# A change to a kernel

A Trainium2 kernel in raw Bass. Each change is traced through the code before it is run; then its result is given, and at the end why.

## The inputs

From the reference program:

~~~python
D_MODEL = 1024
BATCH = 1
SEQ = 512
DEPTH = 2
N_MIXERS = 2
N_SSD_LAYERS = (DEPTH + 1) // 2
N_DSA_LAYERS = DEPTH // 2
EPS = 1e-6
SSD_EXPAND = 2
SSD_D_INNER = SSD_EXPAND * D_MODEL
SSD_HEAD_DIM = 64
SSD_HEADS = SSD_D_INNER // SSD_HEAD_DIM
SSD_GROUPS = 8
SSD_HEADS_PER_GROUP = SSD_HEADS // SSD_GROUPS
SSD_STATE = 128
SSD_CONV = 4
SSD_CHUNK = 128
SSD_GN = SSD_GROUPS * SSD_STATE
SSD_CONV_DIM = SSD_D_INNER + 2 * SSD_GN
SSD_PROJ = SSD_D_INNER + SSD_CONV_DIM + SSD_HEADS
ATT_HEADS = 16
ATT_KV_HEADS = 4
ATT_Q_PER_KV = ATT_HEADS // ATT_KV_HEADS
ATT_HEAD_DIM = 64
IDX_HEADS = 8
IDX_HEAD_DIM = 64
TOPK_MAX = 256
Q_BLOCK = 128
DSA_Q_END = ATT_HEADS * ATT_HEAD_DIM
DSA_K_END = DSA_Q_END + ATT_KV_HEADS * ATT_HEAD_DIM
DSA_V_END = DSA_K_END + ATT_KV_HEADS * ATT_HEAD_DIM
DSA_QI_END = DSA_V_END + IDX_HEADS * IDX_HEAD_DIM
DSA_KI_END = DSA_QI_END + IDX_HEAD_DIM
DSA_PROJ = DSA_KI_END + IDX_HEADS
MOE_GROUPS = 4
MOE_EXPERTS_PER_GROUP = 4
MOE_TOPK = 2
~~~

The reference program's inputs, by name, type and shape:

~~~text
x: float32 [1, 512, 1024]
c: float32 [1, 1024]
ada_w: float32 [2, 1024, 6144]
ada_b: float32 [2, 6144]
norm_mix: float32 [2, 1024]
norm_ffn: float32 [2, 1024]
ssd_w_in: float32 [1, 1024, 6176]
ssd_conv_w: float32 [1, 4, 4096]
ssd_conv_b: float32 [1, 4096]
ssd_dt_bias: float32 [1, 32]
ssd_a_log: float32 [1, 32]
ssd_d: float32 [1, 32]
ssd_norm: float32 [1, 2048]
ssd_w_out: float32 [1, 2048, 1024]
dsa_w_in: float32 [1, 1024, 2120]
dsa_q_norm: float32 [1, 64]
dsa_k_norm: float32 [1, 64]
dsa_w_out: float32 [1, 1024, 1024]
moe_w_group: float32 [2, 1024, 4]
moe_b_group: float32 [2, 4]
moe_w_expert: float32 [2, 1024, 16]
moe_b_expert: float32 [2, 16]
moe_w1: float32 [2, 16, 1024, 256]
moe_w3: float32 [2, 16, 1024, 256]
moe_w2: float32 [2, 16, 256, 1024]
~~~

## The kernel

This version passes the check below. Parts that the changes do not touch are left out, as marked.

~~~python
from contextlib import ExitStack
import numpy as np
import concourse.bass as bass
from concourse import mybir
F32 = mybir.dt.float32
I32 = mybir.dt.int32
ALU = mybir.AluOpType
ACT = mybir.ActivationFunctionType
AX = mybir.AxisListType
P = 128
D = 1024
SEQ = 512
NT = SEQ // P
KD = D // P
# ... lines 15 to 17 left out
DI = 2048
G = 8
HEADS = 32
HD = 64
NS = 128
GC = DI // G
JH = HEADS // G
OFF_Z, OFF_X, OFF_B, OFF_C, OFF_DT = 0, DI, 2 * DI, 2 * DI + G * NS, 2 * DI + 2 * G * NS
CT = DI // P
CONV_TILES = (DI + 2 * G * NS) // P
# ... lines 28 to 36 left out
NE = NG * EG
# ... lines 38 to 40 left out
OVER = 2 * SEQ // (HALF + 1)
# ... lines 42 to 52 left out
BY_LAYER = ("pe_t", "t_ev0", "t_ev1", "pe_h", "a_mt", "d_hid", "pe_ht", "a_ht", "pe_o", "d_yo",
            *(f"y_stored_{i}" for i in range(2)), *(f"exp13_{s}" for s in range(6)), *(f"exp2_{s}" for s in range(6)))
# ... lines 55 to 61 stand in the diff
}
CREDIT = ("pe_df", "pe_st", "pe_yt", "d_bt", "a_ex", "a_yn", "a_ye", "d_skip", "d_cb", "d_w", "d_y", "d_st", "d_mu",
          "d_ad", "p_y")
def build(nc, t):
    with ExitStack() as ctx:
        def sb(name, shape, dt=F32):
            return ctx.enter_context(nc.sbuf_tensor(name, shape, dt))
        sems = {}
        def sem(name):
            if name.split(".")[0] not in BY_LAYER:
                name = name.split(".")[0]
            name = SECOND_LIFE.get(name, (name, 0))[0]
            if name not in sems:
                sems[name] = ctx.enter_context(nc.semaphore(name.replace(".", "_l")))
            return sems[name]
        def count(name, value):
            base, _, use = name.partition(".")
            if use and base in BY_LAYER:
                value = value + SECOND_LIFE.get(name, (name, 0))[1]
            elif use:
                value = value + (int(use) - (base == "x_up")) * PER_USE[base]
            return value + (base in CREDIT)
        def due(value):
            return not isinstance(value, int) or value > 0
# ... lines 86 to 95 left out
            return NP - 3 + ob // 2 + 1 if ob < 6 else NP + ob - 6 + 1
# ... lines 97 to 102 stand in the diff
        bank = [ctx.enter_context(nc.psum_tensor(f"bank{i}", [P, 512], F32)) for i in range(8)]
        xn_dram = [nc.dram_tensor(f"xn_rows{l}", (SEQ, D), F32, kind="Internal").ap() for l in range(2)]
        y_dram = nc.dram_tensor("slot_rows", (NB * P, D), F32, kind="Internal").ap()
        x = sb("x_res", [P, NT, D])
        xn = sb("xn", [P, NT, D])
# ... lines 108 to 114 stand in the diff
        fold = sb("fold", [P, 32])
        iota = sb("iota", [P, P])
        iota_b = sb("iota_b", [P, NB])
        row64 = sb("row64", [P, NE])
        over_base = sb("over_base", [P, NE])
# ... lines 120 to 122 left out
        cond = sb("cond", [P, KD])
        modcol = sb("modcol", [P, 12, KD])
        adab = sb("adab", [P, 12, KD])
        normw = sb("normw", [P, 4, KD])
        acol = sb("acol", [P, 4, KD])
# ... lines 128 to 151 left out
        hT = hT_flat.rearrange("p (k t) -> p k t", k=KD)
        cv = Carve()
        yT = cv(CT, SEQ)
        zs = [cv(NT, GC) for _ in range(2)]
        upad_at = cv.at
        upad = [cv(516) for _ in range(2)]
        cacc = [cv(SEQ) for _ in range(2)]
        th = [cv(SEQ) for _ in range(2)]
# ... lines 160 to 176 stand in the diff
        mv = Carve()
        xg = [mv(D) for _ in range(2)]
        xgT = [mv(KD, P) for _ in range(2)]
# ... lines 180 to 184 left out
        gatebc = mv(D)
# ... lines 186 to 195 left out
        tot, over, cumi, base2 = (mv(NE) for _ in range(4))
        past = mv(NT, NE)
        first, slf, rowf, blk = (mv(2, NT) for _ in range(4))
# ... lines 199 to 238 left out
        w2s = [s.rearrange("p (k n) -> p k n", k=2) for s in down_parts]
# ... lines 240 to 245 stand in the diff
        wqi = wts[:, 4096:8192].rearrange("p (k f) -> p k f", k=KD)
        wo_dsa = ada_buf.rearrange("p (c n) -> p c n", c=KD)
        w_in = t["ssd_w_in"][0].rearrange("(p k) n -> p k n", k=KD)
        ada_d = t["ada_w"].rearrange("l (p k) (j n) -> l j p k n", k=KD, j=6)
        dsa_in = t["dsa_w_in"][0].rearrange("(p k) n -> p k n", k=KD)
        def bc(ap, n):
            return ap.unsqueeze(2).broadcast_to([ap.shape[0], ap.shape[1], n])
        def rep(ap, n):
            return ap.unsqueeze(1).broadcast_to([ap.shape[0], n, ap.shape[1]])
# ... lines 255 to 263 left out
        def _(sp):
            def load_ada(i, buf, s):
                sp.dma_start(buf, ada_d[i // 6, i % 6]).then_inc(s, 16)
            def load_group(g, par):
                s = sem(f"group_w{par}")
                for dst, col, n in ((0, OFF_X, GC), (GC, OFF_B, NS), (GC + NS, OFF_C, NS), (GC + 2 * NS, OFF_Z, GC)):
                    sp.dma_start(gw[par][:, :, dst:dst + n], w_in[:, :, bass.DynSlice(g * n + col, n)]).then_inc(s, 16)
            sp.dma_start(x[:], t["x"][0].rearrange("(t p) d -> p t d", p=P)).then_inc(sem("x_in"), 16)
            for n in range(2):
                for q in range(4):
                    sp.dma_start(ada[n][:, 2 * q:2 * q + 2], ada_d[0, n][:, 2 * q:2 * q + 2]).then_inc(sem(f"ada_first{n}{q}"), 16)
            load_group(0, 0)
            load_group(1, 1)
            sp.wait_ge(sem("pe_ada"), 1)
            load_ada(2, ada[0], sem("ada_in"))
            def ssd_loads(g, par, last):
# ... lines 280 to 282 left out
                sp.wait_ge(sem("pe_ad"), g + 1)
# ... lines 284 to 294 left out
            for g in range(G):
# ... lines 296 to 303 left out
                if g == 0:
                    for n in range(0, OVER * P, SEQ):
                        rows = min(SEQ, OVER * P - n)
# ... lines 307 to 374 left out
        def _(pool):
            credit(pool, [n for n in CREDIT if n[0] == "p" and n[1] == "_"])
            def mask(tile, inside, fill, op, step):
                pool.memset(tile[:], inside)
                pool.drain()
                pool.affine_select(out=tile[:], in_=tile[:], compare_op=op, fill=fill, base=0,
# ... lines 381 to 387 stand in the diff
            pool.iota(iota[:], pattern=[[1, P]], base=0, channel_multiplier=0, allow_small_or_imprecise_dtypes=True)
# ... lines 389 to 398 left out
            def norm(i):
                pool.wait_ge(sem(f"n_sq.{i}"), count(f"n_sq.{i}", NT))
                pool.tensor_scalar(rstd[:, i], ssq[:, i], 1.0 / D, EPS, ALU.mult, ALU.add)
                pool.drain()
                pool.tensor_tensor(rstd[:, i], rstd[:, i], expo[:, 0:NT], ALU.pow).then_inc(sem(f"n_rs.{i}"), 1)
            norm(0)
            def params(gn, par):
# ... lines 406 to 429 stand in the diff
                        pool.wait_ge(sem("pe_st"), count("pe_st", g * (NT - 1) + j))
                    pool.tensor_tensor(xd.rearrange("p (h d) -> p h d", d=HD), xdt.rearrange("p (h d) -> p h d", d=HD),
                                       bc(dte[:, j, bass.DynSlice(g * JH, JH)], HD), ALU.mult).then_inc(sem("p_xd"), 1)
# ... lines 433 to 436 left out
                pool.tensor_tensor(yb, yb, zs[par][:, j], ALU.mult).then_inc(sem("p_y"), 1)
# ... lines 438 to 440 left out
                pool.tensor_tensor(yrs, yrs, expo[:, 0:1], ALU.pow).then_inc(sem("p_rs"), 1)
# ... lines 442 to 453 stand in the diff
            group(G - 2, 0, False)
            group(G - 1, 1, True)
            def moe(l):
                norm(1 + 2 * l)
# ... lines 458 to 460 left out
                def gather(b):
                    if due(2 * (b - 1)):
                        pool.wait_ge(sem(f"pe_t.{l}"), count(f"pe_t.{l}", 2 * (b - 1)))
                    pool.indirect_dma_start(xg[b % 2], None, xn_dram[l],
                                            bass.IndirectOffsetOnAxis(ap=idx[:, b:b + 1], axis=0)).then_inc(sem(f"gath{l}_{b % 2}"), 16)
# ... lines 466 to 494 left out
        def _(pe):
# ... lines 496 to 513 stand in the diff
            def gate(i, banks):
                for k in range(KD):
                    last = pe.matmul(bank[banks[k // 4]][:, (k % 4) * P:(k % 4 + 1) * P],
                                     modcol[:, 3 * i + 2, k:k + 1].broadcast_to([P, P]), ident[:], start=True, stop=True)
# ... lines 518 to 524 left out
            def narrow_sum(n, out, parts, cols):
                pe.wait_ge(sem("a_parts"), n)
                width = cols.stop - cols.start
                for tt in range(NT):
                    last = pe.matmul(out[:, tt * width:(tt + 1) * width], parts[:, tt * P:(tt + 1) * P], fold[:, cols],
# ... lines 530 to 545 stand in the diff
            def project_x(gn, par, j):
                n = gn * NT + j
# ... lines 548 to 552 left out
            def project_z(gn, par, j):
# ... lines 554 to 556 left out
                for k in range(KD):
                    last = mm(bank[2][:, 0:GC], hT[:, k, j * P:(j + 1) * P],
                              gw[par][:, k, 2 * GC:], k, KD)
                last.then_inc(sem("pe_z"), 1)
            def scan_in(g, par, j):
# ... lines 562 to 569 stand in the diff
                if due(g * (NT - 1) + j):
                    pe.wait_ge(sem("d_bt"), count("d_bt", g * (NT - 1) + j))
                for i in range(3 if j < NT - 1 else 2):
# ... lines 573 to 589 stand in the diff
                    pe.wait_ge(sem("d_y"), count("d_y", m))
# ... lines 591 to 599 left out
                if j < NT - 1:
                    pe.wait_ge(sem("p_xd"), g * (NT - 1) + j + 1)
                    pe.wait_ge(sem("d_bt"), count("d_bt", g * (NT - 1) + j + 1))
# ... lines 603 to 612 stand in the diff
            pe.wait_ge(sem("group_w0"), 64)
# ... lines 614 to 618 left out
            pe.matmul(bank[4][:, 0:P], upto[:], aa.rearrange("p c h -> p (c h)"), start=True, stop=True)
# ... lines 620 to 632 stand in the diff
                        project_x(g + 1, 1 - par, j)
                    elif j == 0:
# ... lines 635 to 652 stand in the diff
            def project(c, tt):
                for hh in range(2):
                    last = mm(bank[2 * tt + hh][:], yT[:, c, tt * P:(tt + 1) * P],
                              wo_ssd[(c // 2) % 2][:, c % 2, hh * 512:(hh + 1) * 512], c, CT)
# ... lines 657 to 669 left out
            def moe(l):
# ... lines 671 to 676 left out
                narrow_sum(2 + 2 * l, bank[4], rt_parts, slice(0, NG + NE)).then_inc(sem(f"pe_rt.{l}"), 1)
# ... lines 678 to 680 left out
                pe.matmul(bank[5][:, NT * NE:2 * NT * NE], ones[:], m2, start=True, stop=True).then_inc(sem(f"pe_rank.{l}"), 1)
# ... lines 682 to 685 left out
                def turn_rows(b):
                    par = b % 2
                    pe.wait_ge(sem(f"gath{l}_{par}"), 16 * (b // 2) + 16)
# ... lines 689 to 767 left out
                for first_ob in range(0, OVER, 5):
                    with filled(pe, filling, first_ob):
                        for ob in range(first_ob, first_ob + 5):
                            with filled(pe, filling, ob):
# ... lines 772 to 777 left out
                                        turn_rows(NP + ob + 2)
# ... lines 779 to 786 stand in the diff
            hT_ready(2)
# ... lines 788 to 790 left out
            for j in range(5):
# ... lines 792 to 797 left out
                if j == 1:
                    narrow_sum(3, bank[2], wi_parts, slice(32 - IH, 32)).then_inc(sem("pe_wi"), 1)
            pe.wait_ge(sem("a_qi"), 5)
            def index(tt):
# ... lines 802 to 804 left out
                for h in range(IH):
# ... lines 806 to 808 left out
                    rows = slice((h % 2) * HD, (h % 2 + 1) * HD)
# ... lines 810 to 844 left out
            def scores(u):
                tt, kv = u // 4, u % 4
                w = (tt + 1) * P
                for i in range(4):
                    h = 4 * kv + i
                    rows = slice((h % 2) * HD, (h % 2 + 1) * HD)
# ... lines 851 to 915 left out
        def _(act):
            credit(act, [n for n in CREDIT if n[0] == "a"])
            def copy(out, in_):
                return act.activation(out, in_, ACT.Copy)
            def squares(i):
                for tt in range(NT):
                    if i > 0:
                        act.wait_ge(sem("x_up"), (i - 1) * NT + tt + 1)
                    act.activation(xn[:, tt], x[:, tt], ACT.Square, accum_out=ssq[:, i, tt:tt + 1]).then_inc(sem(f"n_sq.{i}"), 1)
            def norm(i):
# ... lines 926 to 949 stand in the diff
            norm(0)
            parts_out(1, dt_parts, bank[5])
            act.wait_ge(sem("d_v"), 1)
            act.activation(s2, s2, ACT.Exp)
            act.activation(alog, alog, ACT.Exp).then_inc(sem("a_dt"), 1)
            def conv_in(gn, par, j):
                n = gn * NT + j
                if j == 0:
                    act.wait_ge(sem("p_gp"), gn + 1)
# ... lines 959 to 962 left out
                act.activation(cacc[j % 2], bank[j % 2][:], ACT.Identity, bias=gp[par][:, j, 4:5],
                               scale=gp[par][:, j, 3:4]).then_inc(sem("a_xe"), 1)
# ... lines 965 to 968 left out
            def z_tanh(gn, j):
# ... lines 970 to 973 left out
                act.activation(zt, bank[2][:, 0:GC], ACT.Tanh, scale=0.5).then_inc(sem("a_zt"), 1)
# ... lines 975 to 977 left out
            act.wait_ge(sem("d_cs"), 1)
            act.activation(ea, acs, ACT.Exp)
# ... lines 980 to 985 stand in the diff
            for j in range(2, NT):
# ... lines 987 to 1003 stand in the diff
                    act.activation(yn, yb, ACT.Square, scale=0.5 * GC ** -0.5, accum_out=yss).then_inc(sem("a_sq"), 1)
                    if not last:
                        z_tanh(g + 1, j)
# ... lines 1007 to 1024 stand in the diff
                act.wait_ge(sem(f"x_up.{i}"), count(f"x_up.{i}", NT))
# ... lines 1026 to 1032 left out
                act.wait_ge(sem(f"n_xn.{i}"), count(f"n_xn.{i}", NT))
                act.dma_start(xn_dram[l].rearrange("(t p) d -> p t d", p=P), xn[:]).then_inc(sem(f"xn_stored.{l}"), 16)
# ... lines 1035 to 1037 left out
                act.activation(gsh, gsh, ACT.Exp).then_inc(sem(f"a_r.{l}"), 1)
                act.wait_ge(sem(f"d_e.{l}"), count(f"d_e.{l}", 1))
                act.activation(g2, g2, ACT.Exp).then_inc(sem(f"a_r.{l}"), 1)
                def turned(b):
# ... lines 1042 to 1045 left out
                    for k in range(4):
                        act.activation(xgT[par][:, 4 + k, :], bank[1][:, k * P:(k + 1) * P], ACT.Identity,
                                       bias=modcol[:, 3 * i, 4 + k:5 + k], scale=acol[:, i, 4 + k:5 + k])
                    act.drain().then_inc(sem(f"t_ev1.{l}"), 1)
                def gate_tanh(b):
# ... lines 1051 to 1054 left out
                    act.activation(mth, bank[2 + par][:, 0:FH], ACT.Tanh, scale=0.5).then_inc(sem(f"a_mt.{l}"), 1)
                def hidden_turned(b):
# ... lines 1057 to 1059 left out
                    copy(hidT.rearrange("p a b -> p (a b)"), bank[4][:, 0:2 * P]).then_inc(sem(f"a_ht.{l}"), 1)
# ... lines 1061 to 1108 left out
            def turned_qk(tt):
                for gi in (0, 1, 2):
# ... lines 1111 to 1113 left out
                    act.activation(dst, bank[6 + n % 2][:].rearrange("p (a b) -> p a b", b=P), ACT.Copy,
                                   scale=qkw[:, gi // 2:gi // 2 + 1]).then_inc(sem("qk_ev"), 1)
# ... lines 1116 to 1147 left out
            def rinv_out(u):
# ... lines 1149 to 1152 left out
                copy(rbc, bank[4 + n % 2][:]).then_inc(sem("a_pt"), 1)
# ... lines 1154 to 1163 left out
        def _(dve):
# ... lines 1165 to 1168 left out
            def ts_(out, a, s1_, s2_, op0, op1=ALU.bypass):
                if s2_ is None:
                    dve.tensor_scalar(out, a, s1_, None, op0)
                else:
                    dve.tensor_scalar(out, a, s1_, s2_, op0, op1)
                dve.drain()
# ... lines 1175 to 1179 left out
            def ada_sum(buf, chunks, out=None):
                for k in chunks:
                    if k == 0:
                        ins = dve.tensor_scalar(buf[:, 0], buf[:, 0], cond[:, 0:1], None, ALU.mult)
                    else:
                        ins = stt(out if k == KD - 1 and out is not None else buf[:, 0], buf[:, k], cond[:, k:k + 1],
                                  buf[:, 0], ALU.mult, ALU.add)
# ... lines 1187 to 1194 stand in the diff
                    dve.tensor_scalar(xn[:, tt], x[:, tt], rstd[:, i, tt:tt + 1], None, ALU.mult).then_inc(sem(f"n_xn.{i}"), 1)
                if i == 0:
                    first_pieces()
                dve.drain()
                stt(acol[:, i], modcol[:, 3 * i + 1], 1.0, normw[:, i], ALU.add, ALU.mult).then_inc(sem(f"n_col.{i}"), 1)
# ... lines 1200 to 1206 stand in the diff
                    dve.wait_ge(sem(f"pe_gate.{i}"), count(f"pe_gate.{i}", hh + 1))
# ... lines 1208 to 1232 stand in the diff
            ts_(s3, s1, -1.0, None, ALU.mult)
            dve.tensor_tensor(s2, s1, s3, ALU.min).then_inc(sem("d_v"), 1)
            ts_(s1, s1, 0.0, None, ALU.max)
# ... lines 1236 to 1248 left out
            stt(aa, dt, -1.0, rep(alog, NT), ALU.mult, ALU.mult).then_inc(sem("d_a"), 1)
            dve.wait_ge(sem("pe_cs"), 1)
# ... lines 1251 to 1256 left out
            dve.drain().then_inc(sem("d_cs"), 1)
            dve.wait_ge(sem("a_dec"), 1)
            dve.drain().then_inc(sem("d_dt"), 1)
            def conv(gn, par, j):
                n = gn * NT + j
                dve.wait_ge(sem("a_xe"), n + 1)
                for k in range(3):
                    ins = stt(cacc[j % 2], upad[j % 2][:, k:k + SEQ], gp[par][:, j, k:k + 1], cacc[j % 2], ALU.mult, ALU.add)
                    if k < 2:
                        dve.drain()
                ins.then_inc(sem("d_cv"), 1)
# ... lines 1268 to 1271 left out
            def z_silu(gn, par, j):
                n = gn * NT + j
                dve.wait_ge(sem("a_zt"), n + 1)
                stt(zs[par][:, j], zt, 1.0, bank[2][:, 0:GC], ALU.add, ALU.mult).then_inc(sem("d_zs"), 1)
            for j in range(NT):
                conv(0, 0, j)
                z_silu(0, 0, j)
# ... lines 1279 to 1285 stand in the diff
                    dve.wait_ge(sem("pe_xt"), m + 1)
                    dve.tensor_tensor(heads(xdt), heads(bank[3][:, 0:GC]), bc(dt[:, j, hs], HD), ALU.mult).then_inc(sem("d_xdt"), 1)
                    if due(m):
                        dve.wait_ge(sem("p_y"), count("p_y", m))
                    dve.tensor_tensor(heads(skip), heads(bank[3][:, 0:GC]), bc(dsk[:, hs], HD), ALU.mult).then_inc(sem("d_skip"), 1)
# ... lines 1291 to 1295 left out
                    dve.tensor_tensor(cbm, bank[5][:, 0:P], upto[:], ALU.mult).then_inc(sem("d_cb"), 1)
# ... lines 1297 to 1302 stand in the diff
                    if j == 0:
                        dve.tensor_copy(yb, bank[6][:, 0:GC]).then_inc(sem("d_y"), 1)
                    else:
                        dve.tensor_tensor(heads(yb), heads(bank[6][:, GC:2 * GC]), bc(ea[:, j, hs], HD), ALU.mult)
                        dve.drain()
                        dve.tensor_tensor(yb, yb, bank[6][:, 0:GC], ALU.add).then_inc(sem("d_y"), 1)
                    if j == 0:
                        dve.wait_ge(sem("pe_st"), count("pe_st", g * (NT - 1) + j + 1))
                        dve.tensor_copy(state, bank[7][:, 0:GC]).then_inc(sem("d_st"), 1)
                    elif j < NT - 1:
# ... lines 1313 to 1315 left out
                        dve.tensor_tensor(state, state, bank[7][:, 0:GC], ALU.add).then_inc(sem("d_st"), 1)
                    if not last:
                        conv(g + 1, 1 - par, j)
                        z_silu(g + 1, 1 - par, j)
# ... lines 1320 to 1340 stand in the diff
                ada_sum(ada[0], range(KD), late_sum[n]).then_inc(sem("d_late"), 1)
            for tt in range(NT):
                dve.wait_ge(sem("pe_wo"), CT // 2 - 2 + tt + 1)
# ... lines 1344 to 1347 left out
                dve.tensor_tensor(x[:, tt], x[:, tt], xn[:, tt], ALU.add).then_inc(sem("x_up.1"), 1)
            def onehot(dst, vals, mx):
# ... lines 1350 to 1353 left out
                tt_(dst, cand, bc(g3, 4), ALU.is_equal)
            def moe(l):
# ... lines 1356 to 1363 stand in the diff
                dve.wait_ge(sem(f"rt_in.{l}"), count(f"rt_in.{l}", 80))
                tt_(lg, bank[4][:, 0:80].rearrange("p (t e) -> p t e", e=20), rep(rtb, NT), ALU.add)
                onehot(goh, lg[:, :, 0:NG], mx1)
                dve.tensor_tensor(gsh, lg[:, :, 0:NG], bc(mx1, 4), ALU.subtract).then_inc(sem(f"d_g.{l}"), 1)
                by_group = [P, NT, NG, EG]
                group = goh.unsqueeze(3).broadcast_to(by_group)
# ... lines 1370 to 1545 left out
            def mask_scores(u):
# ... lines 1547 to 1550 left out
                for i in range(4):
                    dve.wait_ge(sem("pe_s"), 4 * u + i + 1)
                    dve.tensor_tensor_reduce(out=Sm[u % 2][:, i, 0:w], in0=bank[i][:, 0:w], in1=sel[:, tt, 0:w],
                                             scale=HD ** -0.5, scalar=-3e38, op0=ALU.add, op1=ALU.max,
# ... lines 1555 to 1567 left out
            def output(tt, hh):
# ... lines 1569 to 1572 left out
                ins = dve.tensor_tensor(x[:, tt, half], x[:, tt, half], xo[hh], ALU.add)
# ... lines 1574 to 1606 left out
~~~

## The check

Each version is built for the chip and then run in the instruction-level simulator with its race detector on. The run must end, and the outputs must be finite and agree with the reference within bounds. A version can fail by a data race, a semaphore race, a deadlock, NaN or inf, wrong values, a read of memory that it has not written, or a refusal by the build. The simulator fills memory that was never written with NaN and refuses most reads of bytes that still belong to an earlier tile.

## Change 1, to the kernel above

~~~diff
--- before.py
+++ after.py
@@ -55,7 +55,7 @@
 SECOND_LIFE = {
     **{f"exp13_{s}.1": (f"ada_first0{s}", 16) for s in range(4)}, "exp13_4.1": ("ada_first10", 16), "exp13_5.1": ("ada_first11", 16),
     "exp2_0.1": ("group_w0", 16 * G * 2), "exp2_1.1": ("group_w1", 16 * G * 2), "exp2_2.1": ("wo_in0", 64), "exp2_3.1": ("wo_in1", 64),
-    "exp2_4.1": ("ada_first12", 16), "exp2_5.1": ("ada_first13", 16), "y_stored_0.1": ("c_in", 16), "y_stored_1.1": ("par_in", 160),
+    "exp2_4.1": ("ada_first12", 16), "exp2_5.1": ("ada_first13", 16), "y_stored_0.1": ("c_in", 64), "y_stored_1.1": ("par_in", 112),
     "pe_t.1": ("pe_x", G * NT), "t_ev0.1": ("d_cv", G * NT), "t_ev1.1": ("a_xe", G * NT), "pe_h.1": ("pe_y", G * NT),
     "a_mt.1": ("a_th", G * NT), "d_hid.1": ("d_zs", G * NT), "pe_ht.1": ("pe_xt", G * NT), "a_ht.1": ("a_zt", G * NT),
     "pe_o.1": ("pe_cb", G * NT), "d_yo.1": ("d_xdt", G * NT),
@@ -97,6 +97,8 @@
         def over_use(ob):
             s = over_slot(ob)
             return sum(1 for p in range(NP) if p % 3 == s // 2) + sum(1 for o in range(ob) if over_slot(o) == s)
+        def norm_bank(i, k):
+            return bank[k % 2] if i > 0 else bank[k % 6]
         def credit(eng, names):
             for name in names:
                 eng.sem_inc(sem(name), 1)
@@ -108,7 +110,6 @@
         wts = sb("wts", [P, 4 * EXPERT_SLOT])
         ident = sb("ident", [P, P])
         upto = sb("upto", [P, P])
-        after = sb("after", [P, P])
         before = sb("before", [P, P])
         causal = sb("causal", [P, P])
         ones = sb("ones", [P, P])
@@ -160,17 +161,21 @@
         xdt, skip, xd, yb, yn, zt, state = (cv(GC) for _ in range(7))
         decay, wmat = cv(JH, P), cv(JH, P)
         btok, cbm = cv(P), cv(P)
-        tria = [cv(JH, P) for _ in range(2)]
+        falls = cv(JH, P)
         dtw = xd.rearrange("p (k h) -> p k h", h=HEADS)
         s1, s2 = (v.rearrange("p (t h) -> p t h", h=HEADS) for v in (btok, cbm))
         dt, aa, acs, ea, dte, s3 = (cv(NT, HEADS) for _ in range(6))
         dtb, alog, dsk = cv(HEADS), cv(HEADS), cv(HEADS)
         dt_parts = cacc[1]
         prow, brow = th[0][:, 0:P], th[1][:, 0:P]
+        ada_col = cv(KD)
         cwT = cv(5, CONV_TILES)
         nwT = cv(CT)
         gp = [cv(4, 5) for _ in range(2)]
         gn_w = [cv(2) for _ in range(2)]
+        gacs = [cv(NT, JH) for _ in range(2)]
+        acsT = cv(P)
+        gsel = [cv(NT, JH) for _ in range(2)]
         yss, yrs = cv(1), cv(1)
         gatebc0 = zs[0].rearrange("p a b -> p (a b)")
         xbcT = [xn_flat[:, i * 2048:(i + 1) * 2048].rearrange("p (a b) -> p a b", b=SEQ) for i in range(2)]
@@ -240,6 +245,8 @@
         gw = [s.rearrange("p (k f) -> p k f", k=KD) for s in slot[0:2]]
         wo_ssd = [hT_flat[:, i * 2048:(i + 1) * 2048].rearrange("p (c n) -> p c n", c=2) for i in range(2)]
         ada = [ada_buf.rearrange("p (k n) -> p k n", k=KD), yT.rearrange("p c t -> p (c t)").rearrange("p (k n) -> p k n", k=KD)]
+        small_rows = zs[1].rearrange("p a b -> p (a b)")[0:16, :]
+        ada_pick = cv(GC)
         late_sum = [zs[1].rearrange("p a b -> p (a b)"), work[:, upad_at:upad_at + D]]
         wq = [ada_buf[:, i * 4096:(i + 1) * 4096].rearrange("p (k f) -> p k f", k=KD) for i in range(2)]
         wkv = wts[:, 0:4096].rearrange("p (k f) -> p k f", k=KD)
@@ -381,7 +388,6 @@
                                    pattern=[[-step, P]], channel_multiplier=step)
             mask(ident, 0.0, 1.0, ALU.not_equal, 1)
             mask(upto, 1.0, 0.0, ALU.is_ge, -1)
-            mask(after, 1.0, 0.0, ALU.is_gt, 1)
             mask(before, 1.0, 0.0, ALU.is_gt, -1)
             mask(causal, 0.0, NEG, ALU.is_ge, 1)
             pool.memset(ones[:], 1.0)
@@ -406,24 +412,21 @@
                 pool.tensor_copy(gp[par][:, 0:2, :], cwT[:, :, bass.DynSlice(gn * 2, 2)].rearrange("p a c -> p c a"))
                 pool.tensor_copy(gp[par][:, 2:3, :], cwT[:, :, bass.DynSlice(gn + CT, 1)].rearrange("p a c -> p c a"))
                 pool.tensor_copy(gp[par][:, 3:4, :], cwT[:, :, bass.DynSlice(gn + CT + G, 1)].rearrange("p a c -> p c a"))
+                pool.drain().then_inc(sem("p_gp"), 1)
+            def norm_weights(gn, par):
                 pool.tensor_copy(gn_w[par], nwT[:, bass.DynSlice(gn * 2, 2)])
-                pool.drain().then_inc(sem("p_gp"), 1)
-            def triangle(g, j, m):
-                if due(m - 1):
-                    pool.wait_ge(sem("pe_df"), count("pe_df", m - 1))
-                pool.tensor_tensor(tria[j % 2], rep(upto[:], JH), bc(aa[:, j, bass.DynSlice(g * JH, JH)], P),
-                                   ALU.mult).then_inc(sem("p_tri"), 1)
+                pool.drain()
+            def group_sums(gn, par):
+                pool.tensor_copy(gsel[par], ident[:].rearrange("p (c h) -> p c h", h=HEADS)[:, :, bass.DynSlice(gn * JH, JH)])
+                pool.tensor_copy(gacs[par], acs[:, :, bass.DynSlice(gn * JH, JH)])
+                pool.drain().then_inc(sem("p_gacs"), 1)
             pool.wait_ge(sem("d_par"), 1)
             params(0, 0)
+            norm_weights(0, 0)
             pool.wait_ge(sem("d_dt"), 1)
-            triangle(0, 0, 0)
+            group_sums(0, 0)
             def step(g, j, par, last):
                 m = g * NT + j
-                if not (last and j == NT - 1):
-                    if j < NT - 1:
-                        triangle(g, j + 1, m + 1)
-                    else:
-                        triangle(g + 1, 0, m + 1)
                 if j < NT - 1:
                     pool.wait_ge(sem("d_xdt"), m + 1)
                     if due(g * (NT - 1) + j):
@@ -442,12 +445,15 @@
             def group(g, par, last):
                 if not last:
                     if due(g * NT):
-                        pool.wait_ge(sem("a_ye"), count("a_ye", g * NT))
-                    if due(g * NT):
                         pool.wait_ge(sem("d_mu"), count("d_mu", g * NT))
                     params(g + 1, 1 - par)
                 for j in range(NT):
                     step(g, j, par, last)
+                    if j == 2 and not last:
+                        if due(g * NT):
+                            pool.wait_ge(sem("a_ye"), count("a_ye", g * NT))
+                        norm_weights(g + 1, 1 - par)
+                        group_sums(g + 1, 1 - par)
             with pool.Fori(0, G // 2 - 1) as i:
                 group(i * 2, 0, False)
                 group(i * 2 + 1, 1, False)
@@ -496,18 +502,32 @@
             credit(pe, [n for n in CREDIT if n[:2] == "pe"])
             def mm(out, lhsT, rhs, k, n):
                 return pe.matmul(out, lhsT, rhs, start=(k == 0), stop=(k == n - 1))
-            def ada_columns(rows, at=0):
+            def ada_total(rows, at):
+                for q in range(4):
+                    quarter = slice(32 * q, 32 * q + 32)
+                    last = pe.matmul(bank[7][quarter, at:at + GC], ones[:, 0:32], rows[:, q * GC:(q + 1) * GC], start=True, stop=True)
+                return last
+            def ada_product(n, buf):
                 for k in range(KD):
-                    last = pe.matmul(bank[7][:, GC + at + k:GC + at + k + 1], rows[:, k:D:KD], ones[:, 0:1], start=True, stop=True)
-                return last
+                    if k % 2 == 0:
+                        pe.wait_ge(sem(f"ada_first{n}{k // 2}"), 16)
+                    for q in range(4):
+                        quarter = slice(32 * q, 32 * q + 32)
+                        last = mm(bank[7][quarter, n * GC:(n + 1) * GC], cond[:, k:k + 1].broadcast_to([P, 32]),
+                                  buf[:, k, q * GC:(q + 1) * GC], k, KD)
+                last.then_inc(sem("pe_ada"), 1)
+            def turn_x(i, chunks):
+                for k in chunks:
+                    if i > 0 and k >= 2:
+                        pe.wait_ge(sem(f"n_ev{k % 2}.{i}"), count(f"n_ev{k % 2}.{i}", k // 2))
+                    if i == 0 and k >= 6:
+                        pe.wait_ge(sem(f"n_ev{k % 2}.{i}"), 1)
+                    for tt in range(NT):
+                        last = pe.transpose(norm_bank(i, k)[:, tt * P:(tt + 1) * P], xn[:, tt, k:D:KD], ident[:])
+                    last.then_inc(sem(f"n_tr.{i}"), 1)
             def norm(i):
                 pe.wait_ge(sem(f"n_xn.{i}"), count(f"n_xn.{i}", NT))
-                for k in range(KD):
-                    if k >= 2:
-                        pe.wait_ge(sem(f"n_ev{k % 2}.{i}"), count(f"n_ev{k % 2}.{i}", k // 2))
-                    for tt in range(NT):
-                        last = pe.transpose(bank[k % 2][:, tt * P:(tt + 1) * P], xn[:, tt, k:D:KD], ident[:])
-                    last.then_inc(sem(f"n_tr.{i}"), 1)
+                turn_x(i, range(KD))
             def hT_ready(i):
                 pe.wait_ge(sem(f"n_ev0.{i}"), count(f"n_ev0.{i}", KD // 2))
                 pe.wait_ge(sem(f"n_ev1.{i}"), count(f"n_ev1.{i}", KD // 2))
@@ -530,16 +550,21 @@
                                      start=True, stop=True)
                 return last
             pe.wait_ge(sem("consts"), 1)
-            pe.wait_ge(sem("par_in"), 160)
-            pe.transpose(bank[2][:, 0:P], prow, ident[:])
-            pe.transpose(bank[2][:, P:P + CONV_TILES + CT], brow[0:CONV_TILES + CT, :],
+            pe.wait_ge(sem("c_in"), 64)
+            for k in range(KD):
+                last = pe.transpose(bank[6][:, 16 * k:16 * k + 16], small_rows[:, k:D:KD], ident[0:16, 0:16])
+            last.then_inc(sem("pe_par"), 1)
+            pe.wait_ge(sem("a_c"), 1)
+            pe.wait_ge(sem("d_cond"), 1)
+            ada_product(0, ada[0])
+            pe.wait_ge(sem("n_xn.0"), NT)
+            turn_x(0, range(6))
+            ada_product(1, ada[1])
+            turn_x(0, (6, 7))
+            pe.wait_ge(sem("par_in"), 112)
+            pe.transpose(bank[6][:, P:2 * P], prow, ident[:])
+            pe.transpose(bank[6][:, 2 * P:2 * P + CONV_TILES + CT], brow[0:CONV_TILES + CT, :],
                          ident[0:CONV_TILES + CT, 0:CONV_TILES + CT]).then_inc(sem("pe_par"), 1)
-            pe.wait_ge(sem("d_first"), 1)
-            ada_columns(ada[0][:, 0]).then_inc(sem("pe_ada"), 1)
-            pe.wait_ge(sem("d_first"), 2)
-            pe.wait_ge(sem("d_ada"), 1)
-            ada_columns(ada[1][:, 0]).then_inc(sem("pe_ada"), 1)
-            norm(0)
             hT_ready(0)
             narrow(bank[5], dtw)
             narrow_sum(1, bank[3], dt_parts, slice(0, HEADS)).then_inc(sem("pe_dt"), 1)
@@ -562,8 +587,6 @@
                 m = g * NT + j
                 if j == 0:
                     pe.wait_ge(sem("d_mu"), count("d_mu", g * NT + NT))
-                    if due(g):
-                        pe.wait_ge(sem("d_ad"), count("d_ad", g))
                 cols = slice(j * P, (j + 1) * P)
                 if due(m):
                     pe.wait_ge(sem("d_skip"), count("d_skip", m))
@@ -573,17 +596,19 @@
                     last = pe.transpose(bank[3][:, i * P:(i + 1) * P], xbcT[par][:, i, cols], ident[:])
                 last.then_inc(sem("pe_xt"), 1)
                 if due(m):
+                    pe.wait_ge(sem("a_ex"), count("a_ex", m))
+                if due(m - 1):
+                    pe.wait_ge(sem("a_ye"), count("a_ye", m - 1))
+                if j == 0:
+                    pe.wait_ge(sem("p_gacs"), g + 1)
+                for h in range(JH):
+                    last = pe.matmul(bank[4][:, h * P:(h + 1) * P], gsel[par][:, j, h:h + 1].broadcast_to([P, P]),
+                                     acsT, start=True, stop=True)
+                last.then_inc(sem("pe_df"), 1)
+                if due(m):
                     pe.wait_ge(sem("d_cb"), count("d_cb", m))
                 pe.matmul(bank[5][:, 0:P], xbcT[par][:, 2, cols], xbcT[par][:, 3, cols], start=True, stop=True
                           ).then_inc(sem("pe_cb"), 1)
-                pe.wait_ge(sem("p_tri"), m + 1)
-                if due(m):
-                    pe.wait_ge(sem("a_ex"), count("a_ex", m))
-                turned_ys = m if j == 0 else m - 1
-                if due(turned_ys):
-                    pe.wait_ge(sem("a_ye"), count("a_ye", turned_ys))
-                pe.matmul(bank[4][:], after[:], tria[j % 2].rearrange("p h l -> p (h l)"), start=True, stop=True
-                          ).then_inc(sem("pe_df"), 1)
             def scan_out(g, par, j):
                 m = g * NT + j
                 if due(m):
@@ -603,10 +628,10 @@
                     if due(g * (NT - 1) + j):
                         pe.wait_ge(sem("d_st"), count("d_st", g * (NT - 1) + j))
                     pe.matmul(bank[7][:, 0:GC], btok, xd, start=True, stop=True).then_inc(sem("pe_st"), 1)
-            def turn_y(g, j):
+            def turn_y(g, j, over=True):
                 m = g * NT + j
                 pe.wait_ge(sem("a_yn"), count("a_yn", m + 1))
-                pe.wait_ge(sem("a_ex"), count("a_ex", m + (2 if j < NT - 1 else 1)))
+                pe.wait_ge(sem("a_ex"), count("a_ex", m + (2 if over else 1)))
                 for i in range(2):
                     last = pe.transpose(bank[4][:, i * P:(i + 1) * P], yn[:, i * P:(i + 1) * P], ident[:])
                 last.then_inc(sem("pe_yt"), 1)
@@ -620,13 +645,19 @@
             pe.matmul(bank[4][:, P:2 * P], ones[:], aa.rearrange("p c h -> p (c h)"), start=True, stop=True
                       ).then_inc(sem("pe_cs"), 1)
             project_z(0, 0, 1)
+            pe.wait_ge(sem("d_cs"), 1)
+            pe.transpose(bank[4][:, 2 * P:3 * P], acs.rearrange("p c h -> p (c h)"), ident[:]).then_inc(sem("pe_cs"), 1)
             for j in range(2, NT):
                 project_x(0, 0, j)
                 project_z(0, 0, j)
             pe.wait_ge(sem("d_dt"), 1)
-            def group(g, par, last, even):
+            pe.wait_ge(sem("a_cs"), 1)
+            def group(g, par, first, last, even):
                 for j in range(NT):
                     scan_in(g, par, j)
+                    if j == 0 and not first:
+                        pe.wait_ge(sem("d_ps"), g)
+                        ada_total(ada[0][:, 0], GC).then_inc(sem("pe_ad"), 1)
                     if not last:
                         if j == 0:
                             pe.wait_ge(sem(f"group_w{1 - par}"), even * 64 + (64 if par == 0 else 128))
@@ -635,18 +666,21 @@
                         gate(0, (0, 1))
                     if j > 0:
                         turn_y(g, j - 1)
+                    elif not first:
+                        turn_y(g - 1, NT - 1)
+                        pe.wait_ge(sem("d_ad"), count("d_ad", g))
                     scan_out(g, par, j)
                     if not last:
                         project_z(g + 1, 1 - par, j)
-                pe.wait_ge(sem("d_ps"), g + 1)
-                ada_columns(ada[0][:, 0]).then_inc(sem("pe_ad"), 1)
-                turn_y(g, NT - 1)
             pe.wait_ge(sem("d_ada"), 2)
+            group(0, 0, True, False, 0)
             with pe.Fori(0, G // 2 - 1) as i:
-                group(i * 2, 0, False, i)
-                group(i * 2 + 1, 1, False, i)
-            group(G - 2, 0, False, G // 2 - 1)
-            group(G - 1, 1, True, G // 2 - 1)
+                group(i * 2 + 1, 1, False, False, i)
+                group(i * 2 + 2, 0, False, False, i + 1)
+            group(G - 1, 1, False, True, G // 2 - 1)
+            pe.wait_ge(sem("d_ps"), G)
+            ada_total(ada[0][:, 0], GC).then_inc(sem("pe_ad"), 1)
+            turn_y(G - 1, NT - 1, False)
             pe.wait_ge(sem("a_ye"), count("a_ye", G * NT))
             pe.wait_ge(sem("d_ad"), count("d_ad", G))
             pe.wait_ge(sem("d_gate.0"), count("d_gate.0", 2))
@@ -779,8 +813,8 @@
                                 down_over(ob)
             pe.wait_ge(sem("x_up.1"), count("x_up.1", NT))
             pe.wait_ge(sem("d_late"), 2)
-            ada_columns(late_sum[0])
-            ada_columns(late_sum[1], KD).then_inc(sem("pe_ada"), 1)
+            ada_total(late_sum[0], 0)
+            ada_total(late_sum[1], GC).then_inc(sem("pe_ada"), 1)
             moe(0)
             gate(2, (2, 3))
             norm(2)
@@ -926,24 +960,24 @@
                 act.wait_ge(sem(f"n_col.{i}"), count(f"n_col.{i}", 1))
                 for k in range(1, KD, 2):
                     act.wait_ge(sem(f"n_tr.{i}"), count(f"n_tr.{i}", k + 1))
-                    act.activation(hT[:, k, :], bank[1][:], ACT.Identity, bias=modcol[:, 3 * i, k:k + 1],
+                    act.activation(hT[:, k, :], norm_bank(i, k)[:], ACT.Identity, bias=modcol[:, 3 * i, k:k + 1],
                                    scale=acol[:, i, k:k + 1]).then_inc(sem(f"n_ev1.{i}"), 1)
             def parts_out(n, parts, parts_bank):
                 act.wait_ge(sem("pe_parts"), n)
                 copy(parts, parts_bank[:]).then_inc(sem("a_parts"), 1)
             act.dma_start(ccol[:], t["c"][0].rearrange("(p k) -> p k", k=KD)).then_inc(sem("c_in"), 16)
+            act.dma_start(small_rows[0:12, :], t["ada_b"].rearrange("l (j n) -> (l j) n", j=6)).then_inc(sem("c_in"), 16)
+            act.dma_start(small_rows[12:16:2, :], t["norm_mix"]).then_inc(sem("c_in"), 16)
+            act.dma_start(small_rows[13:16:2, :], t["norm_ffn"]).then_inc(sem("c_in"), 16)
             s = sem("par_in")
-            act.dma_start(dtw, w_in[:, :, OFF_DT:OFF_DT + HEADS]).then_inc(s, 16)
-            act.dma_start(adab[:], t["ada_b"].rearrange("l (j p k) -> p (l j) k", j=6, k=KD)).then_inc(s, 16)
-            act.dma_start(normw[:, 0:4:2], t["norm_mix"].rearrange("l (p k) -> p l k", k=KD)).then_inc(s, 16)
-            act.dma_start(normw[:, 1:4:2], t["norm_ffn"].rearrange("l (p k) -> p l k", k=KD)).then_inc(s, 16)
+            act.dma_start(prow, t["ssd_conv_w"][0].rearrange("a (c p) -> (a c) p", p=P)).then_inc(s, 16)
+            act.dma_start(brow[0:CONV_TILES, :], t["ssd_conv_b"][0].rearrange("(c p) -> c p", p=P)).then_inc(s, 16)
+            act.dma_start(brow[CONV_TILES:CONV_TILES + CT, :], t["ssd_norm"][0].rearrange("(c p) -> c p", p=P)).then_inc(s, 16)
             act.dma_start(dtb, row_bc(t["ssd_dt_bias"][0], HEADS)).then_inc(s, 16)
             act.dma_start(alog, row_bc(t["ssd_a_log"][0], HEADS)).then_inc(s, 16)
             act.dma_start(dsk, row_bc(t["ssd_d"][0], HEADS)).then_inc(s, 16)
-            act.dma_start(prow, t["ssd_conv_w"][0].rearrange("a (c p) -> (a c) p", p=P)).then_inc(s, 16)
-            act.dma_start(brow[0:CONV_TILES, :], t["ssd_conv_b"][0].rearrange("(c p) -> c p", p=P)).then_inc(s, 16)
-            act.dma_start(brow[CONV_TILES:CONV_TILES + CT, :], t["ssd_norm"][0].rearrange("(c p) -> c p", p=P)).then_inc(s, 16)
-            act.wait_ge(sem("c_in"), 16)
+            act.dma_start(dtw, w_in[:, :, OFF_DT:OFF_DT + HEADS]).then_inc(s, 16)
+            act.wait_ge(sem("c_in"), 64)
             act.activation(cond[:], ccol[:], ACT.Tanh, scale=0.5).then_inc(sem("a_c"), 1)
             act.wait_ge(sem("x_in"), 16)
             squares(0)
@@ -980,6 +1014,8 @@
             act.activation(dte, dte, ACT.Exp)
             act.activation(s3, s3, ACT.Exp)
             act.drain().then_inc(sem("a_dec"), 1)
+            act.wait_ge(sem("pe_cs"), 2)
+            copy(acsT, bank[4][:, 2 * P:3 * P]).then_inc(sem("a_cs"), 1)
             conv_tanh(0, 0)
             z_tanh(0, 1)
             conv_tanh(0, 1)
@@ -987,17 +1023,24 @@
                 conv_in(0, 0, j)
                 z_tanh(0, j)
                 conv_tanh(0, j)
-            def group(g, par, last):
+            def group(g, par, first, last):
                 for j in range(NT):
                     m = g * NT + j
+                    if j == 0:
+                        act.wait_ge(sem("p_gacs"), g + 1)
                     act.wait_ge(sem("pe_df"), count("pe_df", m + 1))
+                    for h in range(JH):
+                        act.activation(falls[:, h, :], bank[4][:, h * P:(h + 1) * P], ACT.Relu, bias=gacs[par][:, j, h:h + 1], scale=-1.0)
+                    act.drain()
                     if due(m):
                         act.wait_ge(sem("d_w"), count("d_w", m))
-                    act.activation(decay.rearrange("p h l -> p (h l)"), bank[4][:], ACT.Exp).then_inc(sem("a_ex"), 1)
+                    act.activation(decay, falls, ACT.Exp, scale=-1.0).then_inc(sem("a_ex"), 1)
                     if not last:
                         conv_in(g + 1, 1 - par, j)
                     if j > 0:
                         y_out(g, par, j - 1)
+                    elif not first:
+                        y_out(g - 1, 1 - par, NT - 1)
                     act.wait_ge(sem("p_y"), count("p_y", m + 1))
                     if due(m):
                         act.wait_ge(sem("pe_yt"), count("pe_yt", m))
@@ -1007,18 +1050,18 @@
                         conv_tanh(g + 1, j)
                     act.wait_ge(sem("p_rs"), m + 1)
                     act.activation(yn, yb, ACT.Copy, scale=yrs).then_inc(sem("a_yn"), 1)
-                y_out(g, par, NT - 1)
             def y_out(g, par, j):
                 act.wait_ge(sem("pe_yt"), count("pe_yt", g * NT + j + 1))
                 for i in range(2):
                     act.activation(yT[:, bass.DynSlice(g * 2 + i, 1), j * P:(j + 1) * P],
                                    bank[4][:, i * P:(i + 1) * P].unsqueeze(1), ACT.Copy, scale=gn_w[par][:, i:i + 1])
                 act.drain().then_inc(sem("a_ye"), 1)
+            group(0, 0, True, False)
             with act.Fori(0, G // 2 - 1) as i:
-                group(i * 2, 0, False)
-                group(i * 2 + 1, 1, False)
-            group(G - 2, 0, False)
-            group(G - 1, 1, True)
+                group(i * 2 + 1, 1, False, False)
+                group(i * 2 + 2, 0, False, False)
+            group(G - 1, 1, False, True)
+            y_out(G - 1, 1, NT - 1)
             def moe(l):
                 i = 1 + 2 * l
                 squares(i)
@@ -1187,8 +1230,13 @@
                     if k < KD - 1:
                         dve.drain()
                 return ins
-            def ada_out(i, at=0):
-                return dve.tensor_tensor(modcol[:, i, :], bank[7][:, GC + at:GC + at + KD], adab[:, i, :], ALU.add)
+            def ada_out(i, at, pick, col):
+                dve.tensor_tensor(pick.rearrange("p (r k) -> p r k", k=KD), bank[7][:, at:at + GC].rearrange("p (r k) -> p r k", k=KD),
+                                  bc(fold[:], KD), ALU.mult)
+                dve.drain()
+                dve.tensor_reduce(col, pick.rearrange("p (r k) -> p k r", k=KD), AX.X, ALU.add)
+                dve.drain()
+                return dve.tensor_tensor(modcol[:, i, :], col, adab[:, i, :], ALU.add)
             def norm(i):
                 dve.wait_ge(sem(f"n_rs.{i}"), count(f"n_rs.{i}", 1))
                 for tt in range(NT):
@@ -1200,7 +1248,7 @@
                 dve.drain()
                 for k in range(0, KD, 2):
                     dve.wait_ge(sem(f"n_tr.{i}"), count(f"n_tr.{i}", k + 1))
-                    dve.tensor_scalar(hT[:, k, :], bank[0][:], acol[:, i, k:k + 1], modcol[:, 3 * i, k:k + 1],
+                    dve.tensor_scalar(hT[:, k, :], norm_bank(i, k)[:], acol[:, i, k:k + 1], modcol[:, 3 * i, k:k + 1],
                                       ALU.mult, ALU.add).then_inc(sem(f"n_ev0.{i}"), 1)
             def gate(i, banks, dst):
                 for hh in range(2):
@@ -1208,25 +1256,26 @@
                     dve.tensor_copy(dst.rearrange("p (q k) -> p k q", k=KD)[:, 4 * hh:4 * hh + 4, :],
                                     bank[banks[hh]][:].rearrange("p (k q) -> p k q", k=4)).then_inc(sem(f"d_gate.{i}"), 1)
             def first_pieces():
+                dve.wait_ge(sem("pe_par"), 1)
+                rows = bank[6][:, 0:P].rearrange("p (k i) -> p i k", i=16)
+                dve.tensor_copy(adab[:], rows[:, 0:12, :])
+                dve.tensor_copy(normw[:], rows[:, 12:16, :])
+                dve.drain()
+                dve.wait_ge(sem("pe_ada"), 2)
                 for n in range(2):
-                    for q in range(4):
-                        dve.wait_ge(sem(f"ada_first{n}{q}"), 16)
-                        ins = ada_sum(ada[n], range(2 * q, 2 * q + 2))
-                    ins.then_inc(sem("d_first"), 1)
-                dve.wait_ge(sem("par_in"), 160)
-                for n in range(2):
-                    dve.wait_ge(sem("pe_ada"), n + 1)
-                    ada_out(n).then_inc(sem("d_ada"), 1)
+                    ada_out(n, n * GC, ada_pick, ada_col).then_inc(sem("d_ada"), 1)
+                    dve.drain()
             dve.wait_ge(sem("consts"), 1)
             red(fold[:], ident[:].rearrange("p (g e) -> p e g", e=32), ALU.add)
             dve.wait_ge(sem("a_c"), 1)
             stt(cond[:], cond[:], 1.0, ccol[:], ALU.add, ALU.mult)
             dve.drain()
-            ts_(cond[:], cond[:], 0.5, None, ALU.mult)
+            dve.tensor_scalar(cond[:], cond[:], 0.5, None, ALU.mult).then_inc(sem("d_cond"), 1)
+            dve.drain()
             norm(0)
-            dve.wait_ge(sem("pe_par"), 1)
-            dve.tensor_scalar(cwT.rearrange("p a c -> p (a c)"), bank[2][:, 0:160], 0.5, None, ALU.mult)
-            dve.tensor_scalar(nwT, bank[2][:, 160:160 + CT], 0.5, None, ALU.mult)
+            dve.wait_ge(sem("pe_par"), 2)
+            dve.tensor_scalar(cwT.rearrange("p a c -> p (a c)"), bank[6][:, P:P + 160], 0.5, None, ALU.mult)
+            dve.tensor_scalar(nwT, bank[6][:, P + 160:P + 160 + CT], 0.5, None, ALU.mult)
             dve.drain().then_inc(sem("d_par"), 1)
             dve.wait_ge(sem("pe_dt"), 1)
             tt_(s1, bank[3][:, 0:P].rearrange("p (c h) -> p c h", h=HEADS), rep(dtb, NT), ALU.add)
@@ -1279,7 +1328,16 @@
                 conv_silu(0, 0, j)
             def heads(ap):
                 return ap.rearrange("p (h d) -> p h d", d=HD)
-            def group(g, par, last):
+            def ada_picked(gn):
+                dve.wait_ge(sem("pe_ad"), gn + 1)
+                dve.tensor_tensor(ada_pick.rearrange("p (r k) -> p r k", k=KD), bank[7][:, GC:2 * GC].rearrange("p (r k) -> p r k", k=KD),
+                                  bc(fold[:], KD), ALU.mult)
+                dve.drain()
+                dve.tensor_reduce(ada_col, ada_pick.rearrange("p (r k) -> p k r", k=KD), AX.X, ALU.add)
+                dve.drain()
+                dve.tensor_tensor(modcol[:, bass.DynSlice(gn + 2, 1), :], ada_col.unsqueeze(1),
+                                  adab[:, bass.DynSlice(gn + 2, 1), :], ALU.add).then_inc(sem("d_ad"), 1)
+            def group(g, par, first, last):
                 hs = bass.DynSlice(g * JH, JH)
                 for j in range(NT):
                     m = g * NT + j
@@ -1297,6 +1355,8 @@
                     dve.drain()
                     dve.wait_ge(sem("a_ex"), count("a_ex", m + 1))
                     dve.tensor_tensor(wmat, decay, rep(cbm, JH), ALU.mult).then_inc(sem("d_w"), 1)
+                    if j == 0 and not first:
+                        ada_picked(g - 1)
                     dve.wait_ge(sem("pe_y"), m + 1)
                     if due(m):
                         dve.wait_ge(sem("a_yn"), count("a_yn", m))
@@ -1320,21 +1380,19 @@
                         conv_silu(g + 1, 1 - par, j)
                     elif j == 0:
                         gate(0, (0, 1), gatebc0)
-                    if j == 0:
+                    if j == 1:
                         dve.wait_ge(sem("ada_in"), g * 16 + 16)
                         ada_sum(ada[0], range(0, 3))
-                    if j == 1:
+                    if j == 2:
                         ada_sum(ada[0], range(3, 6))
-                    if j == 2:
+                    if j == 3:
                         ada_sum(ada[0], range(6, KD)).then_inc(sem("d_ps"), 1)
-                dve.wait_ge(sem("pe_ad"), g + 1)
-                dve.tensor_tensor(modcol[:, bass.DynSlice(g + 2, 1), :], bank[7][:, GC:GC + KD].unsqueeze(1),
-                                  adab[:, bass.DynSlice(g + 2, 1), :], ALU.add).then_inc(sem("d_ad"), 1)
+            group(0, 0, True, False)
             with dve.Fori(0, G // 2 - 1) as i:
-                group(i * 2, 0, False)
-                group(i * 2 + 1, 1, False)
-            group(G - 2, 0, False)
-            group(G - 1, 1, True)
+                group(i * 2 + 1, 1, False, False)
+                group(i * 2 + 2, 0, False, False)
+            group(G - 1, 1, False, True)
+            ada_picked(G - 1)
             dve.wait_ge(sem("p_y"), count("p_y", G * NT))
             for n in range(2):
                 dve.wait_ge(sem("ada_in"), 16 * (G + 1 + n))
@@ -1356,8 +1414,10 @@
                 i = 1 + 2 * l
                 if l == 0:
                     dve.wait_ge(sem("pe_ada"), 3)
-                    ada_out(10)
-                    ada_out(11, KD)
+                    ada_out(10, 0, gatebc[:, 0:GC], gatebc[:, GC:GC + KD])
+                    dve.drain()
+                    ada_out(11, GC, gatebc[:, 0:GC], gatebc[:, GC:GC + KD])
+                    dve.drain()
                 gate(i, (2, 3), gatebc)
                 norm(i)
                 dve.wait_ge(sem(f"pe_rt.{l}"), count(f"pe_rt.{l}", 1))
~~~

### Trace

1. Hunks in order.
- SECOND_LIFE: c_in base 64, par_in base 112.
- `norm_bank`: banks 0..5 for norm 0.
- `after` and `tria` removed; falls, ada_col, gacs, acsT, gsel, ada_pick carved; small_rows aliases zs[1] partitions 0..15.
- Pool: params split into params and norm_weights, and group_sums (p_gacs) added in place of triangle; the a_ye wait moves to j==2.
- PE: ada_total and ada_product write bank[7] by quarters; turn_x; small_rows and conv rows turned into bank[6]; scan_in broadcasts acsT into bank[4]; acs transposed into bank[4][:, 2P:3P]; group 0 peeled; turn_y of the last chunk deferred.
- ACT: 4 DMAs on c_in, 7 on par_in; acsT copy (a_cs); Relu into falls, Exp into decay; y_out deferred.
- DVE: ada_out and ada_picked select with fold; d_cond; ada_sum moved to j=1..3.

2. Counts. c_in: ccol plus three small_rows DMAs, 4×16=64. par_in: prow, brow twice, dtb, alog, dsk, dtw, 7×16=112. Both match the waits and SECOND_LIFE. pe_ada: two products, then 3 at the late pair, matching `wait_ge(sem("pe_ada"), 3)`.

3. Does SP overwrite ada[0] early? `sp.wait_ge(sem("pe_ada"), 1)` now follows the last matmul of ada_product(0), and matmuls complete in program order, so the only reader of the first ada[0] has finished.

4. Do the four interleaved accumulation groups in bank[7] clear each other's bits? Each writes partitions 32q..32q+31. The Trainium skill, "PSUM — Partial Sum Buffer", states that first_mm clears bits per bank × written quadrant and groups in different quadrants are independent. ada_product(1) starts after ada_product(0) has ended; it clears bits, and columns 0:256 keep their data. DVE reads both after pe_ada 2. Output starts 0/32/64/96 are legal column tile positions. Values: partition p holds columns (p//32)·256+c; `fold[p,e]` is 1 for e = p%32, so col[p,k] is element 8p+k, the old layout.

5. bank[6] at the start. PE writes columns 0:128 (pe_par 1). DVE copies adab and normw in first_pieces, then `dve.drain()`. PE writes P:2P+48 after `turn_x(0, (6, 7))`, which waits n_ev0.0 ≥ 1; DVE raises that after first_pieces. Ordered. The cwT read P:P+160 spans prow (128) plus 32 bias columns, nwT the next 16. turn_x chunks 0..5 take banks 0..5, chunks 6, 7 take banks 0, 1 behind n_ev0/n_ev1 ≥ 1. No cycle: pe_ada 2 precedes those waits. `hT_ready(0)` stands before banks 5 and 3 are reused. dtw: PE waits par_in 112. DVE lost `wait_ge(sem("par_in"), 160)`, but `pe_par` 2 follows PE's wait on 112. small_rows in zs[1] is read long before z_silu(1,…).

6. bank[4] at cumsum time. The new transpose waits d_cs 1, raised by a DVE drain after its reads. ACT copies acsT after pe_cs 2, and PE waits a_cs before scan_in. acsT[(c h), t] with gsel = ident columns c·32+g·4+h gives out[p,t] = acs[t]; falls = relu(acs[p] − acs[t]); decay = exp(−falls), equal to exp(acs[t]−acs[p]) for t ≥ p as acs falls. Masked entries are 1, finite, and cbm zeroes them.

7. bank[4] in the loop. PE order: df(m), turn_y(m−1), df(m+1). turn_y(m−1) waits a_ex ≥ m+1 (credit aside), so the Relus of df(m) are done. df(m) waits a_ye ≥ m−1, that is y_out(m−2), the last turn before it. For m=4: df(4) waits y_out(2); turn_y(3) waits a_ex 5, which ACT raises before y_out(0,…,3). The tail `turn_y(7, 3, False)` waits 32. falls is rewritten after pe_df(m+1), which followed a_ex(m).

8. Deadlock in the deferred turn? ACT at step m: y_out(m−1) needs pe_yt m; PE's turn_y(m−1) needs a_yn m (previous step) and a_ex m+1 (raised earlier). At j==0 PE first passes `pe.wait_ge(sem("d_ps"), g)`; DVE raises it at j==3 of g−1, needing ada_in, which SP issues behind pe_ad. SP's `wait_ge(sem("pe_ad"), g + 1)` is now met early in group g+1; the group-weight load lines around it are left out. PE waits for group_w after ada_total in the same step. PE waits d_ad g before scan_out; DVE's ada_picked(g−1) stands before its pe_y wait and needs only pe_ad g. No cycle appears.

9. Pool parity buffers. At j==2 of g, Pool writes gn_w, gsel, gacs of parity 1−par, last used by group g−1. `a_ye ≥ g·NT` covers y_out(g−1,…,3), the last gn_w reader, and follows ACT's Relus and PE's df of g−1. For g=0 the buffers are fresh. ACT waits p_gacs g+1 at j==0, and group_sums follows norm_weights with drains. params lost the a_ye wait and keeps d_mu; gp is read by conv_in and conv of group g−1, done before conv_silu.

10. bank[7] at j==0 of group g ≥ 1. Does ada_total collide with DVE's state reads? The last read is j==2 of g−1, raising d_st; d_ps comes after it at j==3 behind drains in ada_sum. The st matmul of (g,0) follows the d_ad wait, and DVE reads the bank next after pe_st. The next ada_total waits d_ps, later than d_ad. First scan: `pe.wait_ge(sem("d_ada"), 2)` stands before group 0. The final ada_total waits d_ps 8; ada_picked(7) waits pe_ad 8; PE waits d_ad 8 before the output projection.

11. modcol row 2 for gate(0) at g=7, j==0: written by ada_picked(0), covered by PE's d_ad waits from g=1 on. ada_picked rewrites ada_pick and ada_col with many drains between uses; in first_pieces a drain follows each ada_out.

12. ada[0] after the shift. ada_sum(g) at j==1 waits ada_in 16g+16; that load follows pe_ad g, ada_total of piece g−1. PE reads ada[0][:,0] after d_ps. ada[1] aliases yT, first written by y_out, long after ada_product(1).

13. Late pair. ada_total writes bank[7] 0:256 and 256:512 after x_up.1 = NT, so DVE has read the projection out of bank 7. DVE reads after pe_ada 3 into gatebc, a MoE-carve buffer aliasing SSD scratch; pe_ada 3 follows x_up.1 and the late_sum reads. `dve.drain()` precedes gate's rewrite of gatebc. PE's next write to bank[7] in moe(0) lies in left-out lines; its norm waits n_xn.1, raised after these reads.

14. DVE neighbours. ada_picked's first instruction follows the wmat write and touches neither wmat nor decay. acol reads modcol after the drain. fold is written by `red`, whose definition is left out, with drains before its first use. cond reaches PE through d_cond. Pool's read of acs follows d_dt. Space: tria and after free 4.5 KiB per partition; falls, ada_pick, acsT and small buffers add about 3.9 KiB.

15. Operands. Stationary operands broadcast with step 0 address one element per partition, and the moving ones are at most 256 wide. DMA destinations `small_rows[12:16:2, :]` step two partitions in dim 0; the Trainium skill does not say whether a DMA accepts that, so a refusal stays possible. ACT biases are static [P,1] slices.

16. Weighing. No printed line shows an unordered access, a count mismatch or a cycle. The riskiest new access is ada_total writing bank[7] mid-scan, closed by `pe.wait_ge(sem("d_ps"), g)` before it and `pe.wait_ge(sem("d_ad"), count("d_ad", g))` after. Residual risks are the partition-stepped DMA and the left-out SP lines. The forecast is a pass.

Verdict before the run: it passes the check (chance of passing: 66 in 100).

### Result

The version passed the check. It also gave the right result on a Trainium2 chip.

## Why change 1 passed

A near version failed with a data race:

~~~text
PsumBankConflict: PSUM bank conflict (core 0): PE WRITE(bank4) and the earlier PE WRITE(bank4) both use PSUM bank 4, partitions 0-31, and nothing orders them: the earlier instruction is PE instruction #192 and engine PE is only synchronized with PE instructions through #188. PSUM collision: two Tensor Engine matmuls from different row tiles (stationary operands at SBUF partitions 0 and 32, tiling mode 32x128) write the same PSUM bank quadrant (partitions 0-127 and 0-127) without ordering. The PE array runs different row tiles of one tiling mode concurrently; on trn2 this is NRT error 1004 (PSUM_COLLISION) at 4 or more fp32 columns per matmul and silently wrong sums at 1-2 columns.
[cut]
~~~

From that version to this one:

~~~diff
--- before.py
+++ after.py
@@ -176,5 +176,5 @@
         gacs = [cv(NT, JH) for _ in range(2)]
         acsT = cv(P)
-        gsel = [cv(NT) for _ in range(2)]
+        gsel = [cv(NT, JH) for _ in range(2)]
         yss, yrs = cv(1), cv(1)
         gatebc0 = zs[0].rearrange("p a b -> p (a b)")
@@ -418,5 +418,5 @@
                 pool.drain()
             def group_sums(gn, par):
-                pool.tensor_copy(gsel[par].unsqueeze(2), fold[:].rearrange("p (c g) -> p c g", g=G)[:, :, bass.DynSlice(gn, 1)])
+                pool.tensor_copy(gsel[par], ident[:].rearrange("p (c h) -> p c h", h=HEADS)[:, :, bass.DynSlice(gn * JH, JH)])
                 pool.tensor_copy(gacs[par], acs[:, :, bass.DynSlice(gn * JH, JH)])
                 pool.drain().then_inc(sem("p_gacs"), 1)
@@ -603,7 +603,6 @@
                     pe.wait_ge(sem("p_gacs"), g + 1)
                 for h in range(JH):
-                    rows = slice(32 * h, 32 * h + 32)
-                    last = pe.matmul(bank[4][:, h * P:(h + 1) * P], gsel[par][rows, j:j + 1].broadcast_to([32, P]),
-                                     acsT[rows, :], start=True, stop=True)
+                    last = pe.matmul(bank[4][:, h * P:(h + 1) * P], gsel[par][:, j, h:h + 1].broadcast_to([P, P]),
+                                     acsT, start=True, stop=True)
                 last.then_inc(sem("pe_df"), 1)
                 if due(m):
@@ -648,8 +647,5 @@
             project_z(0, 0, 1)
             pe.wait_ge(sem("d_cs"), 1)
-            for h in range(JH):
-                last = pe.matmul(bank[4][32 * h:32 * h + 32, 2 * P:3 * P], acs.rearrange("p c (g h) -> p h c g", h=JH)[:, h],
-                                 ident[:], start=True, stop=True)
-            last.then_inc(sem("pe_cs"), 1)
+            pe.transpose(bank[4][:, 2 * P:3 * P], acs.rearrange("p c h -> p (c h)"), ident[:]).then_inc(sem("pe_cs"), 1)
             for j in range(2, NT):
                 project_x(0, 0, j)
~~~

The most fragile place is the new loop in `scan_in`: four matmuls write `bank[4][:, h * P:(h + 1) * P]` back to back, with no wait between them, all on partitions 0-127.

In the near version each one took `gsel[par][rows, j:j + 1]` and `acsT[rows, :]` with `rows = slice(32 * h, 32 * h + 32)`, so the stationary operands started at partitions 0, 32, 64 and 96: four row tiles. The message names bank 4, stationary operands at partitions 0 and 32 and tiling mode 32x128, which among the printed lines only h = 0 and h = 1 of that loop match.

The rule comes from the message, and the Trainium skill, "PSUM — Partial Sum Buffer", agrees: different row tiles of one tiling mode may not write one bank × quadrant at once, and disjoint columns do not help; program order does not separate them.

This version uses `gsel[par][:, j, h:h + 1].broadcast_to([P, P])` against the whole `acsT`. The contraction spans 128 partitions from partition 0, so there is one row tile and the matmuls run in program order. For that, gsel grew to `cv(NT, JH)` and holds ident columns c·32 + g·4 + h. The quarter writes into `bank[7]` are column tiles on separate quadrants, which the same page allows. The chip run gave the right result.

The trace in hindsight. Steps 7 and 10 carried the forecast by ordering bank[4] and bank[7] across engines. The trace never asked whether the four `pe_df` matmuls come from different row tiles: step 6 checked their values, step 15 their strides, and step 16 ranked ada_total riskiest.

Step 14 is false: "about 3.9 KiB". The additions are 512 + 256 + 128 + 8 + 32 + 32 = 968 floats, 3872 bytes, 3.8 KiB.

Steps 8, 13 and 14 rested on left-out lines (SP loads, moe(0), `red`), as did the conv_silu order in step 9. The result settles step 15: the build accepted `small_rows[12:16:2, :]` and the chip output was right.

To carry over. When a change puts several back-to-back matmuls into one PSUM bank, check the start partition and height of each stationary operand and the tiling mode: slices at 0, 32, 64, 96 are separate row tiles and, in one tiling mode and without ordering, collide on a shared bank × quadrant, while full 128-partition operands do not.
